# A change to a kernel

A Trainium2 kernel in Tile. Each change is traced through the code before it is run; then its result is given, and at the end why.

## The inputs

From the reference program:

~~~python
D_MODEL = 1024
BATCH = 1
SEQ = 2048
DEPTH = 1
GRID_W = 64
CTX_LEN = 256
N_MIXERS = 4
N_MOD = 6
EPS = 1e-6
FFN_HIDDEN = -(-8 * D_MODEL // (3 * 256)) * 256
GLA_HEADS = 4
GLA_QK = D_MODEL // 2
GLA_VD = D_MODEL
GLA_DK = GLA_QK // GLA_HEADS
GLA_DV = GLA_VD // GLA_HEADS
GLA_RANK = 16
GLA_GATE_NORM = 16.0
GLA_CHUNK = 64
GLA_IN = 2 * GLA_QK + GLA_VD + D_MODEL + 2 * GLA_RANK
HY_SHORT = 3
HY_BANDS = 16
HY_EMB = 1 + 2 * HY_BANDS
HY_FILTER_DIM = 64
HY_DECAY_TARGET = 1e-2
HY_FAST_DECAY = 0.3
HY_SLOW_DECAY = 1.5
ML_HEADS = 4
ML_INNER = 2 * D_MODEL
ML_DH = ML_INNER // ML_HEADS
ML_BLOCK = 4
ML_NBLOCKS = ML_INNER // ML_BLOCK
ML_CONV = 3
ML_CHUNK = 64
S5_GROUP = 16
S5_GROUPS = D_MODEL // S5_GROUP
S5_STATE = 64
S5_DT_MIN = 1e-3
S5_DT_MAX = 1e-1
N_GLA = (DEPTH + 3) // N_MIXERS
N_HY = (DEPTH + 2) // N_MIXERS
N_ML = (DEPTH + 1) // N_MIXERS
N_S5 = DEPTH // N_MIXERS
kernel_name = 'hybrid_gla_hyena_mlstm_s5_trunk'
~~~

The reference program's inputs, by name, type and shape:

~~~text
x: float32 [1, 2048, 1024]
c: float32 [1, 1024]
ctx: float32 [1, 256, 1024]
c_ctx: float32 [1024]
mod_w: float32 [1, 1024, 6144]
mod_b: float32 [1, 6144]
norm_g: float32 [1, 4, 1024]
ffn_w_in: float32 [1, 1024, 5632]
ffn_w_out: float32 [1, 2816, 1024]
gla_w_in: float32 [1, 1024, 3104]
gla_w_gate: float32 [1, 2, 16, 512]
gla_b_gate: float32 [1, 2, 512]
gla_norm_g: float32 [1, 256]
gla_w_out: float32 [1, 1024, 1024]
hy_w_in: float32 [0, 1024, 3072]
hy_conv_w: float32 [0, 3, 3072]
hy_conv_b: float32 [0, 3072]
hy_f_w1: float32 [0, 33, 64]
hy_f_b1: float32 [0, 64]
hy_f_w2: float32 [0, 64, 64]
hy_f_b2: float32 [0, 64]
hy_f_w3: float32 [0, 64, 2048]
hy_f_freq: float32 [0, 64]
hy_f_bias: float32 [0, 1024]
hy_w_out: float32 [0, 1024, 1024]
ml_w_in: float32 [0, 1024, 4096]
ml_conv_w: float32 [0, 3, 2048]
ml_conv_b: float32 [0, 2048]
ml_w_q: float32 [0, 512, 4, 4]
ml_w_k: float32 [0, 512, 4, 4]
ml_w_v: float32 [0, 512, 4, 4]
ml_w_gates: float32 [0, 2, 6144, 8]
ml_b_gates: float32 [0, 2, 8]
ml_norm_g: float32 [0, 2048]
ml_skip: float32 [0, 2048]
ml_w_out: float32 [0, 2048, 1024]
s5_lam_re: float32 [0, 2, 64, 64]
s5_lam_im: float32 [0, 2, 64, 64]
s5_log_dt: float32 [0, 2, 64]
s5_b_re: float32 [0, 64, 64, 16]
s5_b_im: float32 [0, 64, 64, 16]
s5_c_re: float32 [0, 64, 16, 64]
s5_c_im: float32 [0, 64, 16, 64]
s5_d: float32 [0, 1024]
s5_w_glu: float32 [0, 1024, 2048]
~~~

## The kernel

This version passes the check below. Parts that the changes do not touch are left out, as marked.

~~~python
from contextlib import ExitStack
import concourse.bass as bass
from concourse import mybir
from concourse.masks import make_identity
from concourse._compat import with_exitstack
F32 = mybir.dt.float32
F32R = mybir.dt.float32r
I32 = mybir.dt.int32
AF = mybir.ActivationFunctionType
ALU = mybir.AluOpType
PSUM = bass.MemoryType.PSUM
DRAM = bass.MemoryType.DRAM
D = 1024
S = 2048
SC = 256
F = 2816
H = 4
DK = 128
DV = 256
EPS = 1e-6
KT = D // 128
GT = 512
NG = S // GT
NC_ = S // 128
# ... lines 25 to 27 left out
def trunk(ctx, tc, x, cx, modw, cols, rows, consts, wqkr, wv, wglr, wgate, wout, w1, w2, out):
# ... lines 29 to 31 left out
    cst = ctx.enter_context(tc.tile_pool(name="cst", bufs=1))
    dram = ctx.enter_context(tc.tile_pool(name="dram", bufs=1, space=DRAM))
    q_d = [dram.tile([H, 128, GT], F32, name=f"q_d{g}") for g in range(NG)]
    k_d = [dram.tile([H, 128, GT], F32, name=f"k_d{g}") for g in range(NG + 1)]
    v_d = [dram.tile([4, 128, D], F32, name=f"v_d{g}") for g in range(NG + 1)]
    r_d = [dram.tile([KT, 128, GT], F32, name=f"r_d{g}") for g in range(NG)]
# ... lines 38 to 51 left out
    A_d = [dram.tile([1, D], F32, name=f"A_d{j}") for j in range(2)]
    lnDb = cst.tile([128, NC_ + 2, H, 2], F32, name="lnDb")
    fb = cst.tile([128, NC_, H], F32, name="fb")
    Tb = cst.tile([128, H, DV], F32, name="Tb")
    def split(src, hi, lo, e_hi="act"):
        if e_hi == "act":
            nc.scalar.copy(out=hi, in_=src)
        else:
            nc.vector.tensor_copy(out=hi, in_=src)
        nc.vector.tensor_sub(out=lo, in0=src, in1=hi.bitcast(F32))
    def rstd_of(pool, ss, n, width, tag):
        m = pool.tile([128, n], F32, name="m" + tag, tag="m" + tag, bufs=3)
        nc.gpsimd.tensor_scalar(out=m, in0=ss, scalar1=1.0 / width, scalar2=EPS, op0=ALU.mult, op1=ALU.add)
        rs = pool.tile([128, n], F32, name="r" + tag, tag="r" + tag, bufs=3)
        nc.gpsimd.tensor_tensor(out=rs, in0=m, in1=nhalf[:, 0:n], op=ALU.pow)
        return rs
    def mm3(ps, ahi, alo, bhi, blo, start, stop):
        nc.tensor.matmul(out=ps, lhsT=ahi, rhs=bhi, start=start, stop=False)
        nc.tensor.matmul(out=ps, lhsT=ahi, rhs=blo, start=False, stop=False)
        nc.tensor.matmul(out=ps, lhsT=alo, rhs=bhi, start=False, stop=stop)
    def norm_tile(pool, src, rtag):
        junk = pool.tile([128, D], F32, name="xh", tag="xh", bufs=4)
        ss = pool.tile([128, 1], F32, name="ss", tag="ss", bufs=3)
        nc.scalar.activation(out=junk, in_=src, func=AF.Square, accum_out=ss)
        rs = rstd_of(pool, ss, 1, float(D), rtag)
        nc.vector.tensor_scalar_mul(out=junk, in0=src, scalar1=rs[:, 0:1])
        return junk
    def transp_mod(psp, ptag, nb, xhs, k, dst, sc, sh):
        n = len(xhs)
        tp = psp.tile([128, 512], F32, name="tp", tag=ptag, bufs=nb)
        for t in range(n):
# ... lines 83 to 91 stand in the diff
            xt = hp.tile([128, D], F32, name="xt", tag="xt", bufs=2)
# ... lines 93 to 107 stand in the diff
        pm = [prop.tile([128, 512], F32, name=f"pm{n}") for n in range(3)]
        macc = [pro.tile([128, 512], F32, name=f"macc{a}") for a in range(2)]
        for k in range(KT):
            mw = pro.tile([128, 2048], F32, name="mw", tag="mw", bufs=4)
            for n in range(2):
                sync.dma_start(out=mw[:, 1024 * n:1024 * n + 1024], in_=modw[128 * k:128 * k + 128, 1024 * n:1024 * n + 1024])
            for n in range(3):
                nc.tensor.matmul(out=pm[n][0:2, :], lhsT=siluT[:, k, :], rhs=mw[:, 512 * n:512 * n + 512],
                                 start=(k == 0), stop=(k == KT - 1))
            for a in range(2):
                if k == 0:
                    nc.vector.tensor_scalar_mul(out=macc[a], in0=mw[:, 1536:2048], scalar1=silu[:, a, 0:1])
# ... lines 120 to 125 stand in the diff
        pmc = prop.tile([128, 16, 2], F32, name="pmc")
        pmd = prop.tile([128, 2, 4, 2], F32, name="pmd")
        for n in range(12):
            nc.tensor.transpose(out=pmc[:, n, :], in_=mrow[:, 128 * n:128 * n + 128], identity=ident[0:2, 0:2])
# ... lines 130 to 132 left out
        for a in range(2):
            nc.vector.tensor_add(out=mcol[:, a, 0, :], in0=pmc[:, 0:8, a], in1=col[:, 16:24])
            nc.vector.tensor_add(out=mcol[:, a, 1, 0:4], in0=pmc[:, 8:12, a], in1=col[:, 24:28])
            nc.vector.tensor_add(out=mcol[:, a, 1, 4:8], in0=pmd[:, a, :, 0], in1=col[:, 28:32])
# ... lines 137 to 143 stand in the diff
    wgl_hi = c1.tile([128, KT, 128], F32R, name="wgl_hi")
    wgl_lo = c1.tile([128, KT, 128], F32R, name="wgl_lo")
# ... lines 146 to 165 stand in the diff
            nc.vector.tensor_scalar_mul(out=t1[:, 0:512], in0=t1[:, 0:512], scalar1=col[:, 99:100])
# ... lines 167 to 174 stand in the diff
            transp_mod(ps1, "tp", 2, xhs, k, hf[:, 0:n], mcol[:, a, 1, k:k + 1], mcol[:, a, 0, k:k + 1])
            split(hf[:, 0:n], hi[k][:, 0:n], lo[k][:, 0:n], "dve")
        return hi, lo
    def load_w(src, tag, wpool, width=1024):
        nb = 5 if tag else 3
        w = wpool.tile([128, width], F32, name="wf" + tag, tag="wf" + tag, bufs=2)
        sync.dma_start(out=w, in_=src)
        hi = wpool.tile([128, width], F32R, name="whi" + tag, tag="whi" + tag, bufs=nb)
        lo = wpool.tile([128, width], F32R, name="wlo" + tag, tag="wlo" + tag, bufs=nb)
        split(w, hi, lo)
        return hi, lo
    ev = [0]
    def evac(dst, src):
        ev[0] += 1
        if ev[0] % 2:
            nc.scalar.copy(out=dst, in_=src)
        else:
            nc.vector.tensor_copy(out=dst, in_=src)
    def col_proj(src, h, n, dst):
        whi, wlo = load_w(src, "", wp)
        ps = ps1.tile([128, 512], F32, name="pj", tag="pj", bufs=2)
# ... lines 196 to 206 stand in the diff
        for t2 in range(2):
            t = 2 * tp + t2
            for k in range(KT):
                whi, wlo = pieces[k // 4]
# ... lines 211 to 217 stand in the diff
    def proj_glr(h, n, i):
        ps = ps1.tile([128, 512], F32, name="pj", tag="pj", bufs=2)
        for k in range(KT):
            mm3(ps[:, 0:n], wgl_hi[:, k, :], wgl_lo[:, k, :], h[0][k][:, 0:n], h[1][k][:, 0:n], k == 0, k == KT - 1)
        nc.vector.tensor_copy(out=glrS[i][0:96, 0:n], in_=ps[0:96, 0:n])
        nc.vector.tensor_sub(out=glrS[i][32:64, 0:n], in0=ps[32:64, 0:n], in1=glrS[i][32:64, 0:n].bitcast(F32))
    prev = {"lnDf": None}
    def gla_stages(g, i, c, first):
        is_ctx = g == NG
# ... lines 227 to 241 stand in the diff
                nc.tensor.matmul(out=pre, lhsT=glrS[i][:, 128 * c:128 * c + 128], rhs=wg[z], start=True, stop=True)
                ab = gp.tile([128, 512], F32, name="ab", tag="ab", bufs=2)
                nc.scalar.activation(out=ab, in_=pre, func=AF.Abs)
                nc.scalar.activation(out=ab, in_=ab, func=AF.Exp, scale=-1.0)
                nc.scalar.activation(out=ab, in_=ab, func=AF.Ln, bias=1.0)
                nc.vector.scalar_tensor_tensor(out=ab, in0=pre, scalar=0.0, in1=ab, op0=ALU.min, op1=ALU.subtract)
                ghi = gp.tile([128, 512], F32R, name="ghi", tag="ghi", bufs=2)
# ... lines 249 to 257 stand in the diff
                ghi, glo = e["g"][z]
                eq = gp.tile([128, H, 128], F32, name="eq", tag="eq", bufs=2) if not is_ctx else None
                ek = gp.tile([128, H, 128], F32, name="ek", tag="ek", bufs=2)
                lnD = gp.tile([128, H, 2], F32, name="lnDf", tag="lnDf", bufs=2) if z == 0 else lnDb[:, gc]
                last = 127 if z == 0 else 0
                for hh in range(2):
                    B = gtile([128, 2, 130], "B")
                    for h2 in range(2):
                        h = 2 * hh + h2
                        nc.tensor.matmul(out=B[:, h2, :], lhsT=ghi[:, 128 * h:128 * h + 128], rhs=Mz[z], start=True, stop=False)
                        nc.tensor.matmul(out=B[:, h2, :], lhsT=glo[:, 128 * h:128 * h + 128], rhs=Mz[z], start=False, stop=True)
                    hs = slice(2 * hh, 2 * hh + 2)
                    nc.scalar.activation(out=ek[:, hs, :], in_=B[:, :, 0:128], func=AF.Exp, scale=-1.0)
                    if not is_ctx:
                        nc.scalar.activation(out=eq[:, hs, :], in_=B[:, :, 0:128], func=AF.Exp)
                    nc.vector.tensor_copy(out=lnD[:, hs, 0:1], in_=B[:, :, 128:129])
                    nc.vector.tensor_copy(out=lnD[:, hs, 1:2], in_=B[:, :, last:last + 1])
                nc.vector.tensor_mul(out=ek, in0=e["kc"], in1=ek)
                e["ks"].append(ek)
                if not is_ctx:
                    nc.vector.scalar_tensor_tensor(out=eq, in0=e["qc"], scalar=DK ** -0.5, in1=eq, op0=ALU.mult, op1=ALU.mult)
                    e["qs"].append(eq)
                    if z == 1:
                        st.dma_start(out=qb_d[gc], in_=eq)
                if z == 0:
                    if prev["lnDf"] is not None:
                        fz = gp.tile([128, H], F32, name="fz", tag="fz", bufs=2)
                        nc.vector.tensor_add(out=fz, in0=prev["lnDf"][:, :, 1], in1=lnD[:, :, 0])
# ... lines 286 to 291 stand in the diff
                for z in range(2):
                    sc = gtile([128, H, 128], "sc")
                    for h in range(H):
                        nc.tensor.matmul(out=sc[:, h, :], lhsT=e["ks"][z][:, h, :], rhs=e["qs"][z][:, h, :], start=True, stop=True)
                    p = gp.tile([128, H, 128], F32, name=f"p{z}", tag="ab", bufs=2)
                    nc.vector.tensor_tensor(out=p.bitcast(I32), in0=sc.bitcast(I32),
                                            in1=mask[z].unsqueeze(1).to_broadcast([128, H, 128]), op=ALU.bitwise_and)
                    e["pm"].append(p)
            e["kt"] = []
            for z in range(2):
                kt = gtile([128, H, 128], "kt")
                for h in range(H):
                    nc.tensor.transpose(out=kt[:, h, :], in_=e["ks"][z][:, h, :], identity=ident)
                khi = gp.tile([128, H, 128], F32R, name="khi", tag="khi", bufs=2)
                klo = gp.tile([128, H, 128], F32R, name="klo", tag="klo", bufs=2)
                split(kt, khi, klo)
                e["kt"].append((khi, klo))
            if not is_ctx:
                nc.vector.tensor_add(out=e["pm"][0], in0=e["pm"][0], in1=e["pm"][1])
                e["phi"] = gp.tile([128, H, 128], F32R, name="phi", tag="phi", bufs=1)
                e["plo"] = gp.tile([128, H, 128], F32R, name="plo", tag="plo", bufs=1)
                split(e["pm"][0], e["phi"], e["plo"], "dve")
                e["qhi"] = gp.tile([128, H, 128], F32R, name="qhi", tag="qhi", bufs=1)
                e["qlo"] = gp.tile([128, H, 128], F32R, name="qlo", tag="qlo", bufs=1)
                split(e["qs"][0], e["qhi"], e["qlo"], "dve")
                e["shi"] = gp.tile([128, H, DV], F32R, name="shi", tag="shi", bufs=1)
                e["slo"] = gp.tile([128, H, DV], F32R, name="slo", tag="slo", bufs=1)
# ... lines 319 to 321 left out
                    nc.vector.scalar_tensor_tensor(out=e["slo"][:, h, :], in0=Tf[:, h, :], scalar=f,
                                                   in1=e["shi"][:, h, :].bitcast(F32), op0=ALU.mult, op1=ALU.subtract)
        def s3():
            vhi, vlo = e["vhi"], e["vlo"]
            for z in range(2):
# ... lines 327 to 348 left out
                if z == 1:
                    if is_ctx and c == 1:
                        fx = gp.tile([128, H], F32, name="fx", tag="fx", bufs=1)
                        nc.vector.tensor_add(out=fx, in0=lnDb[:, NC_ + 1, :, 1], in1=lnDb[:, NC_, :, 0])
                        nc.scalar.activation(out=fx, in_=fx, func=AF.Exp)
                        for h in range(H):
                            nc.vector.scalar_tensor_tensor(out=Tb[:, h, :], in0=ub[:, h, :], scalar=fx[:, h:h + 1],
                                                           in1=Tb[:, h, :], op0=ALU.mult, op1=ALU.add)
                    elif not is_ctx:
                        st.dma_start(out=ub_d[gc], in_=ub.rearrange("p h v -> p (h v)"))
            if is_ctx:
                return
            osb = gp.tile([128, H, DV], F32, name="osb", tag="osb", bufs=1)
            for hh in range(2):
                o = gtile([128, 2, DV], "o")
                for h2 in range(2):
                    h = 2 * hh + h2
                    vs = slice(DV * h, DV * h + DV)
                    mm3(o[:, h2, :], e["phi"][:, h, :], e["plo"][:, h, :], vhi[:, vs], vlo[:, vs], True, False)
                    mm3(o[:, h2, :], e["qhi"][:, h, :], e["qlo"][:, h, :], e["shi"][:, h, :], e["slo"][:, h, :], False, True)
                nc.scalar.copy(out=osb[:, 2 * hh:2 * hh + 2, :], in_=o)
# ... lines 370 to 387 stand in the diff
        us = []
        st8 = {}
        def accum(sg, k0):
            if k0 == 0:
                st8[sg] = mp.tile([128, D], F32, name="acc", tag="acc", bufs=1)
            acc = st8[sg]
            for k in range(k0, k0 + 1):
                mw = mp.tile([128, D], F32, name="xt", tag="xt", bufs=2)
                sync.dma_start(out=mw, in_=modw[128 * k:128 * k + 128, D * sg:D * sg + D])
                if k == 0:
                    nc.vector.tensor_scalar_mul(out=acc, in0=mw, scalar1=silu[:, 0, 0:1])
                else:
                    nc.vector.scalar_tensor_tensor(out=acc, in0=mw, scalar=silu[:, 0, k:k + 1], in1=acc,
                                                   op0=ALU.mult, op1=ALU.add)
        def finish(sg):
            acc = st8[sg]
            if sg in (2, 5):
                j = 0 if sg == 2 else 1
                b1 = mp.tile([128, D], F32, name="xt", tag="xt", bufs=2)
                sync.dma_start(out=b1, in_=rows[2 * j:2 * j + 1, :].to_broadcast([128, D]))
                for n in range(2):
                    ps = ps1.tile([128, 512], F32, name="pj", tag="pj", bufs=2)
                    nc.tensor.matmul(out=ps, lhsT=ones, rhs=acc[:, 512 * n:512 * n + 512], start=True, stop=True)
                    nc.vector.tensor_add(out=b1[:, 512 * n:512 * n + 512], in0=ps, in1=b1[:, 512 * n:512 * n + 512])
                b2 = mp.tile([128, D], F32, name="xt", tag="xt", bufs=2)
                sync.dma_start(out=b2, in_=rows[2 * j + 1:2 * j + 2, :].to_broadcast([128, D]))
                nc.vector.tensor_mul(out=b1, in0=b1, in1=b2)
                st.dma_start(out=A_d[j], in_=b1[0:1, :])
            else:
                ps = ps1.tile([128, KT, 2], F32, name="pj", tag="pj", bufs=2)
                for k in range(KT):
                    nc.tensor.matmul(out=ps[:, k, :], lhsT=acc[:, 128 * k:128 * k + 128], rhs=ones[:, 0:2], start=True, stop=True)
                nc.vector.tensor_add(out=mcol[:, 2, sg - 3, :], in0=ps[:, :, 0], in1=col[:, 16 + 8 * sg:24 + 8 * sg])
                if sg == 4:
                    nc.vector.scalar_tensor_tensor(out=mcol[:, 2, 1, :], in0=mcol[:, 2, 1, :], scalar=1.0,
                                                   in1=col[:, 80:88], op0=ALU.add, op1=ALU.mult)
        for sg in (2, 3, 4, 5):
            for k0 in range(KT):
# ... lines 426 to 440 stand in the diff
        pu = proj_units(g, h, GT)
        nq = 17
        extra = {}
        xh_n = []
        if g + 1 < NG:
            for t in range(4):
                extra[18 + t] = lambda t=t: xh_n.extend(norm_rows(x[GT * (g + 1) + 128 * t:GT * (g + 1) + 128 * t + 128, :], 1))
# ... lines 448 to 498 stand in the diff
            qb = sp.tile([128, H, 128], F32, name="qb2", tag="qb2", bufs=2)
# ... lines 500 to 508 stand in the diff
                f = fb[:, gc, h:h + 1]
                nc.scalar.activation(out=shi[:, h, :], in_=Tb[:, h, :], func=AF.Copy, scale=f)
                nc.vector.scalar_tensor_tensor(out=slo[:, h, :], in0=Tb[:, h, :], scalar=f, in1=shi[:, h, :].bitcast(F32),
                                               op0=ALU.mult, op1=ALU.subtract)
            for h in range(H):
                nc.vector.scalar_tensor_tensor(out=Tb[:, h, :], in0=Tb[:, h, :], scalar=fb[:, gc, h:h + 1], in1=ub[:, h, :],
                                               op0=ALU.mult, op1=ALU.add)
            qhi = sp.tile([128, H, 128], F32R, name="qhi2", tag="qhi2", bufs=2)
            qlo = sp.tile([128, H, 128], F32R, name="qlo2", tag="qlo2", bufs=2)
            split(qb, qhi, qlo, "dve")
            e["q"], e["s"] = (qhi, qlo), (shi, slo)
        def b1():
            (qhi, qlo), (shi, slo), op = e["q"], e["s"], e["op"]
            ss = sp.tile([128, H], F32, name="ssh", tag="ssh", bufs=3)
            on = sp.tile([128, H, DV], F32, name="on", tag="on", bufs=2)
            for hh in range(2):
                o = ps2.tile([128, 2, DV], F32, name="o2", tag="pa", bufs=4)
                for h2 in range(2):
                    h = 2 * hh + h2
                    mm3(o[:, h2, :], qhi[:, h, :], qlo[:, h, :], shi[:, h, :], slo[:, h, :], True, True)
                hs = slice(2 * hh, 2 * hh + 2)
                nc.vector.tensor_add(out=op[:, hs, :], in0=o, in1=op[:, hs, :])
                for h2 in range(2):
                    h = 2 * hh + h2
                    nc.scalar.activation(out=on[:, h, :], in_=op[:, h, :], func=AF.Square, accum_out=ss[:, h:h + 1])
# ... lines 534 to 551 stand in the diff
                                                   op0=ALU.mult, op1=ALU.mult)
                split(rt[:, ks, :], ohi[:, ks, :], olo[:, ks, :], "dve")
            e["o"] = (ohi, olo)
        def b3(n):
            ohi, olo = e["o"]
            if n == 0:
                e["y"] = sq.tile([128, D], F32, name="y2", tag="y2", bufs=2)
# ... lines 559 to 567 stand in the diff
            y, ss2, pys = e["y"], e["ss2"], e["py"]
            xt = sq.tile([128, D], F32, name="xt2", tag="xt2", bufs=2)
            sync.dma_start(out=xt, in_=x[128 * gc:128 * gc + 128, :])
            sst = sq.tile([128, 1], F32, name="sst", tag="sst", bufs=2)
            nc.gpsimd.tensor_tensor(out=sst, in0=ss2[:, 0:1], in1=ss2[:, 1:2], op=ALU.add)
            rs = rstd_of(sq, sst, 1, float(D), "y")
            for n in range(2):
                ns = slice(512 * n, 512 * n + 512)
                nc.vector.scalar_tensor_tensor(out=y[:, ns], in0=pys[n], scalar=rs[:, 0:1], in1=A2[:, ns],
                                               op0=ALU.mult, op1=ALU.mult)
# ... lines 578 to 584 stand in the diff
            transp_mod(ps2, "pa", 4, xhs, k, hf, mcol[:, 2, 1, k:k + 1], mcol[:, 2, 0, k:k + 1])
            st.dma_start(out=h2_d[g][k], in_=hf)
# ... lines 587 to 601 stand in the diff
        bk[i][3](0)
        if i + 1 < NC_:
            bk[i + 1][2]()
        if i + 2 < NC_:
            bk[i + 2][1]()
        bk[i][3](1)
        if i + 3 < NC_:
            bk[i + 3][0]()
        for _ in range(4):
            if pend:
                pend.pop(0)()
# ... lines 613 to 638 stand in the diff
                pg = ps3.tile([128, 512], F32, name="pg", tag="pgu", bufs=4)
                pu = ps3.tile([128, 512], F32, name="pu", tag="pgu", bufs=4)
                for j, ps in enumerate((pg, pu)):
                    whi, wlo = load_w(w1[2 * f + j], "", w3)
                    for k in range(KT):
# ... lines 644 to 660 stand in the diff
                    mm3(po[t], a[0][:, ts], a[1][:, ts], w[0], w[1], f == f0, f == f1 - 1)
                nt = 4
                for f in fs[:-nt]:
# ... lines 664 to 667 left out
                for t in range(4):
                    for f, w in zip(fs[-nt:], ws):
                        mm_out(f, t, w)
                    if pi == 0:
                        nc.scalar.copy(out=y[t][:, ns], in_=po[t])
                    else:
                        nc.vector.tensor_add(out=y[t][:, ns], in0=y[t][:, ns], in1=po[t])
# ... lines 675 to 702 stand in the diff
    import numpy as np
    f = np.float32
    a = {}
    a["x"] = np.ascontiguousarray(i["x"][0])
    a["cx"] = np.ascontiguousarray(i["ctx"][0])
# ... lines 708 to 717 left out
    a["rows"] = np.ascontiguousarray(np.stack([mb[2 * D:3 * D], ng[1], mb[5 * D:6 * D], ng[3]]))
    t = np.arange(128)
    tp = t[:, None]
    cs = np.zeros((128, 516), f)
    cs[:, 0:128] = -(tp <= t[None]).astype(f)
# ... lines 723 to 749 left out
def kernel(**inputs):
# ... lines 751 to 757 left out
    args = [nc.dram_tensor(n, arrays[n].shape, mybir.dt.from_np(arrays[n].dtype), kind="ExternalInput").ap()
            for n in _ORDER]
    args.append(nc.dram_tensor("out_0_dram", (S, D), F32, kind="ExternalOutput").ap())
# ... lines 761 to 764 left out
~~~

## The check

Each version is built for the chip and then run in the instruction-level simulator with its race detector on. The run must end, and the outputs must be finite and agree with the reference within bounds. A version can fail by a data race, a semaphore race, a deadlock, NaN or inf, wrong values, a read of memory that it has not written, or a refusal by the build. The simulator fills memory that was never written with NaN and refuses most reads of bytes that still belong to an earlier tile. Tile gives a tile its slot at its first write; tiles of one tag take their slots in the order in which the code first writes them, while other ready work may be reordered; a deadlock over slots is found when the kernel is built. The race detector takes semaphore waits and drains, with what follows from them, as order. Queue order serves between TensorE's matmuls and transposes, except in the row-tile case below; on another engine it does not order a compute instruction's write after an earlier compute instruction's read, whatever the distance. It also counts as data races, when nothing orders them, two engines on one PSUM bank and 32-partition quadrant, reads included; two matmuls from different row tiles of one tiling mode into one bank and quadrant; and two Pool instructions in which different Q7 cores both read or both write the same 16 partitions, the cores being counted from each operand's start partition. A wait on an engine's compute instruction covers its earlier compute instructions. Most reads of SBUF or PSUM bytes last written under another tensor's name are refused, padding included.

## Change 1, to the kernel above

~~~diff
--- before.py
+++ after.py
@@ -83,9 +83,11 @@
             nc.tensor.transpose(out=tp[:, 128 * t:128 * t + 128], in_=xhs[t][:, 128 * k:128 * k + 128], identity=ident)
         nc.scalar.activation(out=dst, in_=tp[:, 0:128 * n], func=AF.Identity, scale=sc, bias=sh)
     p1 = ExitStack()
+    p1t = ExitStack()
+    hk = p1t.enter_context(tc.tile_pool(name="hk", bufs=2, side="right"))
+    wp = p1t.enter_context(tc.tile_pool(name="wp", bufs=2, side="right"))
     c1 = p1.enter_context(tc.tile_pool(name="c1", bufs=1))
     hp = p1.enter_context(tc.tile_pool(name="hp", bufs=2))
-    wp = p1.enter_context(tc.tile_pool(name="wp", bufs=2))
     def norm_rows(src, nt):
         xhs = []
         for t in range(nt):
@@ -93,15 +95,12 @@
             sync.dma_start(out=xt, in_=src[128 * t:128 * t + 128, :])
             xhs.append(norm_tile(hp, xt, "a"))
         return xhs
-    xh_ctx = norm_rows(cx, SC // 128)
-    none16 = cst.tile([128, 16], F32, name="none16")
-    nc.gpsimd.memset(none16, -1.0)
     silu = cst.tile([128, 2, KT], F32, name="silu")
     sil = silu.rearrange("p a k -> p (a k)")
     nc.scalar.preload_act_table_set("natural_log_exp_and_others")
     nc.scalar.activation(out=sil, in_=col[:, 0:16], func=AF.Exp, scale=-1.0)
     nc.vector.tensor_scalar_add(out=sil, in0=sil, scalar1=1.0)
-    nc.gpsimd.tensor_tensor(out=sil, in0=sil, in1=none16, op=ALU.pow)
+    nc.vector.reciprocal(out=sil, in_=sil)
     nc.vector.tensor_mul(out=sil, in0=sil, in1=col[:, 0:16])
     siluT = silu.rearrange("p a k -> p k a")
     with tc.tile_pool(name="pro", bufs=1) as pro, tc.tile_pool(name="prop", bufs=1, space=PSUM) as prop:
@@ -120,6 +119,8 @@
                 else:
                     nc.vector.scalar_tensor_tensor(out=macc[a], in0=mw[:, 1536:2048], scalar=silu[:, a, k:k + 1], in1=macc[a],
                                                    op0=ALU.mult, op1=ALU.add)
+            if k == 4:
+                xh_ctx = norm_rows(cx, SC // 128)
         mrow = pro.tile([2, 1536], F32, name="mrow")
         for n in range(3):
             nc.scalar.copy(out=mrow[:, 512 * n:512 * n + 512], in_=pm[n][0:2, :])
@@ -137,7 +138,8 @@
             nc.vector.scalar_tensor_tensor(out=mcol[:, a, 1, :], in0=mcol[:, a, 1, :], scalar=1.0, in1=col[:, 64:72],
                                            op0=ALU.add, op1=ALU.mult)
     gp = p1.enter_context(tc.tile_pool(name="gp", bufs=1, reuse_waits="tile"))
-    ps1 = p1.enter_context(tc.tile_pool(name="ps1", bufs=1, space=PSUM, reuse_waits="tile"))
+    ps1 = p1t.enter_context(tc.tile_pool(name="ps1", bufs=1, space=PSUM, reuse_waits="tile"))
+    psg = p1.enter_context(tc.tile_pool(name="psg", bufs=1, space=PSUM, reuse_waits="tile", side="right"))
     mask = [c1.tile([128, 128], I32, name=f"mask{z}") for z in range(2)]
     Mz = [c1.tile([128, 130], F32R, name=f"Mz{z}") for z in range(2)]
     Tf = gp.tile([128, H, DV], F32, name="Tf")
@@ -146,20 +148,20 @@
     glrS = [c1.tile([128, GT], F32R, name=f"glrS{i}") for i in range(2)]
     wg = [c1.tile([128, 512], F32R, name=f"wg{z}") for z in range(2)]
     def load_consts():
-        ctf = hp.tile([128, D], F32, name="ctf", tag="xh", bufs=4)
+        ctf = hp.tile([128, D], F32, name="ctf", tag="xt", bufs=2)
         sync.dma_start(out=ctf[:, 0:516], in_=consts)
         for z in range(2):
             nc.vector.tensor_copy(out=mask[z], in_=ctf[:, 128 * z:128 * z + 128])
             nc.vector.tensor_copy(out=Mz[z], in_=ctf[:, 256 + 130 * z:256 + 130 * z + 130])
         lo = wgl_lo.rearrange("p k m -> p (k m)")
-        t0 = hp.tile([128, D], F32, name="t0", tag="xh", bufs=4)
+        t0 = hp.tile([128, D], F32, name="t0", tag="xt", bufs=2)
         sync.dma_start(out=t0, in_=wglr)
         split(t0, wgl_hi.rearrange("p k m -> p (k m)"), lo)
         for i in range(2):
             nc.vector.tensor_copy(out=glrS[i].rearrange("p (a b) -> p a b", b=128),
                                   in_=ones.unsqueeze(1).to_broadcast([128, 4, 128]))
         for z in range(2):
-            t1 = hp.tile([128, D], F32, name="t1", tag="xh", bufs=4)
+            t1 = hp.tile([128, D], F32, name="t1", tag="xt", bufs=2)
             sync.dma_start(out=t1[:, 0:512], in_=wgate[z])
             nc.vector.tensor_copy(out=wg[z], in_=t1[:, 0:512])
             nc.vector.tensor_sub(out=t1[:, 0:512], in0=t1[:, 0:512], in1=wg[z].bitcast(F32))
@@ -167,8 +169,8 @@
             nc.vector.scalar_tensor_tensor(out=wg[z], in0=wg[z].bitcast(F32), scalar=col[:, 98:99], in1=t1[:, 0:512],
                                            op0=ALU.mult, op1=ALU.add)
     def make_h(xhs, nt, a):
-        hi = [hp.tile([128, GT], F32R, name="hhi", tag="hhi", bufs=10) for k in range(KT)]
-        lo = [hp.tile([128, GT], F32R, name="hlo", tag="hlo", bufs=10) for k in range(KT)]
+        hi = [hk.tile([128, GT], F32R, name="hhi", tag="hhi", bufs=10) for k in range(KT)]
+        lo = [hk.tile([128, GT], F32R, name="hlo", tag="hlo", bufs=10) for k in range(KT)]
         n = 128 * nt
         for k in range(KT):
             hf = hp.tile([128, GT], F32, name="hf", tag="hf", bufs=2)
@@ -196,11 +198,11 @@
         for k in range(KT):
             mm3(ps[:, 0:n], whi[:, 128 * k:128 * k + 128], wlo[:, 128 * k:128 * k + 128], h[0][k][:, 0:n], h[1][k][:, 0:n],
                 k == 0, k == KT - 1)
-        sb = hp.tile([128, GT], F32, name="stg", tag="stg", bufs=2)
+        sb = hk.tile([128, GT], F32, name="stg", tag="stg", bufs=2)
         evac(sb[:, 0:n], ps[:, 0:n])
         st.dma_start(out=dst, in_=sb[:, 0:n])
     def proj_v(h, g, dq, tp, cache):
-        if dq not in cache:
+        if dq not in cache or g == NG - 1:
             cache[dq] = [load_w(wv[dq, kh], "", wp) for kh in range(2)]
         pieces = cache[dq]
         ps = ps1.tile([128, 2, 256], F32, name="pj", tag="pj", bufs=2)
@@ -211,7 +213,7 @@
                 ks = slice(256 * (k % 4), 256 * (k % 4) + 256)
                 mm3(ps[:, t2, :], h[0][k][:, 128 * t:128 * t + 128], h[1][k][:, 128 * t:128 * t + 128],
                     whi[:, ks], wlo[:, ks], k == 0, k == KT - 1)
-        sb = hp.tile([128, 2, 256], F32, name="stg", tag="stg", bufs=2)
+        sb = hk.tile([128, 2, 256], F32, name="stg", tag="stg", bufs=2)
         evac(sb, ps)
         for t2 in range(2):
             st.dma_start(out=v_d[g][2 * tp + t2, :, 256 * dq:256 * dq + 256], in_=sb[:, t2, :])
@@ -227,15 +229,15 @@
         gc = (NC_ + c) if is_ctx else 4 * g + c
         e = {}
         def gtile(shape, name):
-            return ps1.tile(shape, F32, name=name, tag="ga", bufs=4)
+            return psg.tile(shape, F32, name=name, tag="ga", bufs=4)
         def s0():
             e["kc"] = gp.tile([128, H, 128], F32, name="kc", tag="kc", bufs=1)
             sync.dma_start(out=e["kc"], in_=k_d[g][:, :, 128 * c:128 * c + 128].rearrange("h p t -> p h t"))
             if not is_ctx:
                 e["qc"] = gp.tile([128, H, 128], F32, name="qc", tag="qc", bufs=1)
                 sync.dma_start(out=e["qc"], in_=q_d[g][:, :, 128 * c:128 * c + 128].rearrange("h p t -> p h t"))
-            vc = gp.tile([128, D], F32, name="vc", tag="vc", bufs=1)
-            sync.dma_start(out=vc, in_=v_d[g][c])
+            e["vc"] = gp.tile([128, D], F32, name="vc", tag="vc", bufs=1)
+            sync.dma_start(out=e["vc"], in_=v_d[g][c])
             e["g"] = []
             for z in range(2):
                 pre = gtile([128, 512], "pre")
@@ -249,9 +251,6 @@
                 glo = gp.tile([128, 512], F32R, name="glo", tag="glo", bufs=2)
                 split(ab, ghi, glo, "dve")
                 e["g"].append((ghi, glo))
-            e["vhi"] = gp.tile([128, D], F32R, name="vhi", tag="vhi", bufs=1)
-            e["vlo"] = gp.tile([128, D], F32R, name="vlo", tag="vlo", bufs=1)
-            split(vc, e["vhi"], e["vlo"])
         def s1():
             e["ks"], e["qs"] = [], []
             for z in range(2):
@@ -286,6 +285,9 @@
                         nc.scalar.activation(out=fz, in_=fz, func=AF.Exp)
                         e["fz"] = fz
                     prev["lnDf"] = lnD
+            e["vhi"] = gp.tile([128, D], F32R, name="vhi", tag="vhi", bufs=1)
+            e["vlo"] = gp.tile([128, D], F32R, name="vlo", tag="vlo", bufs=1)
+            split(e["vc"], e["vhi"], e["vlo"])
         def s2():
             e["pm"] = []
             if not is_ctx:
@@ -370,18 +372,30 @@
             st.dma_start(out=op_d[gc], in_=osb.rearrange("p h v -> p (h v)"))
         return [s0, s1, s2, s3]
     def proj_units(g, h, n):
-        u = [lambda: proj_glr(h, n, 1 if g == NG else g % 2)]
+        u = []
+        glr = lambda: proj_glr(h, n, 1 if g == NG else g % 2)
+        if g != NG:
+            u.append(glr)
         cache = {}
         for hd in range(H):
             u.append(lambda hd=hd: col_proj(wqkr[4 + hd], h, n, k_d[g][hd][:, 0:n]))
-        for dq in range(4):
-            for tp in range(n // 256):
-                u.append(lambda dq=dq, tp=tp: proj_v(h, g, dq, tp, cache))
+        uq = [lambda hd=hd: col_proj(wqkr[hd], h, n, q_d[g][hd]) for hd in range(H)]
+        if g == NG - 1:
+            u += uq
+            for tp in range(2):
+                for dq in range(4):
+                    u.append(lambda dq=dq, tp=tp: proj_v(h, g, dq, tp, cache))
+        else:
+            for dq in range(4):
+                for tp in range(n // 256):
+                    u.append(lambda dq=dq, tp=tp: proj_v(h, g, dq, tp, cache))
+            if g != NG:
+                u += uq
         if g != NG:
-            for hd in range(H):
-                u.append(lambda hd=hd: col_proj(wqkr[hd], h, n, q_d[g][hd]))
             for j in range(KT):
                 u.append(lambda j=j: col_proj(wqkr[8 + j], h, GT, r_d[g][j]))
+        else:
+            u.append(glr)
         return u
     def mod_units():
         mp = hp
@@ -426,15 +440,19 @@
                 us.append(lambda sg=sg, k0=k0: accum(sg, k0))
             us.append(lambda sg=sg: finish(sg))
         return us
-    load_consts()
     h = make_h(xh_ctx, SC // 128, 1)
-    hn = [make_h(norm_rows(x[0:GT, :], 4), 4, 0)]
-    for u in proj_units(NG, h, SC):
+    pu = proj_units(NG, h, SC)
+    for i, u in enumerate(pu):
+        if i == 6:
+            hn = [make_h(norm_rows(x[0:GT, :], 4), 4, 0)]
+        if i == 6:
+            load_consts()
         u()
     stages = []
     for c in range(2):
         stages += gla_stages(NG, 1, c, c == 0)
     gaps = (2, 1, 2, 1)
+    LAST_AT = 13
     mu = []
     for g in range(NG):
         h = hn[0]
@@ -448,51 +466,70 @@
         if g == 1:
             mu = mod_units()
         wait = 0
+        last = g == NG - 1
+        if last:
+            tail = pu[-3:]
+            pu = pu[:-3]
         for i, u in enumerate(pu):
             u()
-            if i + 1 == nq:
+            if not last and i + 1 == nq:
                 for c in range(4):
                     stages += gla_stages(g, g % 2, c, False)
             if i in extra:
                 extra[i]()
             if mu and i >= 1:
                 mu.pop(0)()
-            left = len(pu) - 1 - i
-            if g == NG - 1 and i + 1 >= nq:
-                for _ in range(2):
-                    if stages:
+            if last:
+                if i + 1 >= LAST_AT:
+                    while stages:
                         stages.pop(0)()
+                    for f in slots.get(i + 1 - LAST_AT, ()):
+                        f()
+                elif stages:
+                    stages.pop(0)()
             else:
                 wait -= 1
                 if stages and wait <= 0:
                     ph = (len(stages) - 1) % 4
                     stages.pop(0)()
                     wait = gaps[3 - ph]
+            if g == NG - 2 and i + 1 == len(pu):
+                slots = {}
+                for c in range(4):
+                    for z, f in enumerate(gla_stages(g + 1, (g + 1) % 2, c, False)):
+                        slots.setdefault(2 * c + z, []).append(f)
         if g + 1 < NG:
             hn[0] = make_h(xh_n, 4, 0)
-    for f in stages:
-        f()
+    p1.close()
     nc.vector.tensor_add(out=fb[:, 0:NC_ - 1, :], in0=lnDb[:, 1:NC_, :, 1], in1=lnDb[:, 0:NC_ - 1, :, 0])
     nc.vector.tensor_add(out=fb[:, NC_ - 1, :], in0=lnDb[:, NC_, :, 1], in1=lnDb[:, NC_ - 1, :, 0])
     fbf = fb.rearrange("p c h -> p (c h)")
     nc.scalar.activation(out=fbf, in_=fbf, func=AF.Exp)
-    p1.close()
     p2 = ExitStack()
+    p2t = ExitStack()
     sp = p2.enter_context(tc.tile_pool(name="sp", bufs=2, reuse_waits="tile"))
     c2 = p2.enter_context(tc.tile_pool(name="c2", bufs=1, reuse_waits="tile"))
-    sq = p2.enter_context(tc.tile_pool(name="sq", bufs=2, reuse_waits="tile"))
-    ps2 = p2.enter_context(tc.tile_pool(name="ps2", bufs=1, space=PSUM, reuse_waits="tile"))
-    A2 = sq.tile([128, D], F32, name="A2", tag="A2", bufs=1)
-    wo_hi = c2.tile([128, KT, D], F32R, name="wo_hi")
-    wo_lo = c2.tile([128, KT, D], F32R, name="wo_lo")
-    def load_wo():
-        sync.dma_start(out=A2, in_=A_d[0].to_broadcast([128, D]))
-        for k in range(KT):
-            w = sq.tile([128, D], F32, name="wof", tag="xt2", bufs=2)
+    ps2 = p2t.enter_context(tc.tile_pool(name="ps2", bufs=1, space=PSUM, reuse_waits="tile", side="right"))
+    wo = {}
+    def load_wo(ks, pool, spool):
+        for k in ks:
+            wo[k] = [pool.tile([128, D], F32R, name=f"wo_{n}{k}") for n in ("hi", "lo")]
+        for k in ks:
+            w = spool.tile([128, D], F32, name="wof", tag="xt2", bufs=2)
             sync.dma_start(out=w, in_=wout[128 * k:128 * k + 128, :])
-            split(w, wo_hi[:, k, :], wo_lo[:, k, :])
+            split(w, *wo[k])
     def back(gc):
         e = {}
+        def rload():
+            rt = sp.tile([128, KT, 128], F32, name="rt", tag="rt", bufs=3)
+            src = r_d[gc // 4][:, :, 128 * (gc % 4):128 * (gc % 4) + 128].rearrange("k p t -> p k t")
+            nh = 1 if gc < NC_ - 2 else 2
+            w = KT // nh
+            for z in range(nh):
+                sync.dma_start(out=rt[:, w * z:w * z + w, :], in_=src[:, w * z:w * z + w, :])
+                if nh > 1:
+                    nc.scalar.activation(out=rt[:, w * z:w * z + w, :], in_=rt[:, w * z:w * z + w, :], func=AF.Silu)
+            e["rt"] = rt
         def b0():
             ub = sp.tile([128, H, DV], F32, name="ub2", tag="ub2", bufs=2)
             sync.dma_start(out=ub.rearrange("p h v -> p (h v)"), in_=ub_d[gc])
@@ -500,9 +537,9 @@
             sync.dma_start(out=qb, in_=qb_d[gc])
             op = sp.tile([128, H, DV], F32, name="op2", tag="op2", bufs=4)
             sync.dma_start(out=op.rearrange("p h v -> p (h v)"), in_=op_d[gc])
-            rt = sp.tile([128, KT, 128], F32, name="rt", tag="rt", bufs=3)
-            e["dma"] = sync.dma_start(out=rt, in_=r_d[gc // 4][:, :, 128 * (gc % 4):128 * (gc % 4) + 128].rearrange("k p t -> p k t"))
-            e["op"], e["rt"] = op, rt
+            e["op"] = op
+            if gc < NC_ - 2:
+                rload()
             shi = sp.tile([128, H, DV], F32R, name="shi2", tag="shi2", bufs=2)
             slo = sp.tile([128, H, DV], F32R, name="slo2", tag="slo2", bufs=2)
             for h in range(H):
@@ -534,18 +571,19 @@
             rs = rstd_of(sp, ss, H, float(DV), "h")
             for h in range(H):
                 nc.vector.tensor_scalar_mul(out=on[:, h, :], in0=op[:, h, :], scalar1=rs[:, h:h + 1])
-            nc.scalar.activation(out=e["rt"], in_=e["rt"], func=AF.Silu)
             e["on"] = on
+            if gc < NC_ - 2:
+                nc.scalar.activation(out=e["rt"], in_=e["rt"], func=AF.Silu)
         def b2():
             on, rt = e["on"], e["rt"]
-            ohi = sq.tile([128, KT, 128], F32R, name="ohi", tag="ohi", bufs=2)
-            olo = sq.tile([128, KT, 128], F32R, name="olo", tag="olo", bufs=2)
+            ohi = (c2 if gc % 2 else c2b).tile([128, KT, 128], F32R, name="ohi", tag="ohi", bufs=1)
+            olo = (c2 if gc % 2 else c2b).tile([128, KT, 128], F32R, name="olo", tag="olo", bufs=1)
             for kh in range(2):
+                ks = slice(4 * kh, 4 * kh + 4)
                 tp = ps2.tile([128, 4, 128], F32, name="tp2", tag="pa", bufs=4)
                 for k4 in range(4):
                     k = 4 * kh + k4
                     nc.tensor.transpose(out=tp[:, k4, :], in_=on[:, k // 2, 128 * (k % 2):128 * (k % 2) + 128], identity=ident)
-                ks = slice(4 * kh, 4 * kh + 4)
                 for j in range(2):
                     nc.vector.scalar_tensor_tensor(out=rt[:, 4 * kh + j:4 * kh + 4:2, :], in0=tp[:, j:4:2, :],
                                                    scalar=col[:, 96 + j:97 + j], in1=rt[:, 4 * kh + j:4 * kh + 4:2, :],
@@ -559,9 +597,9 @@
                 e["ss2"] = sq.tile([128, 2], F32, name="ss2", tag="ss2", bufs=2)
                 e["py"] = []
             ns = slice(512 * n, 512 * n + 512)
-            py = ps2.tile([128, 512], F32, name="py", tag="py", bufs=4)
+            py = ps2y.tile([128, 512], F32, name="py", tag="py", bufs=4)
             for k in range(KT):
-                mm3(py, ohi[:, k, :], olo[:, k, :], wo_hi[:, k, ns], wo_lo[:, k, ns], k == 0, k == KT - 1)
+                mm3(py, ohi[:, k, :], olo[:, k, :], wo[k][0][:, ns], wo[k][1][:, ns], k == 0, k == KT - 1)
             nc.scalar.activation(out=e["y"][:, ns], in_=py, func=AF.Square, accum_out=e["ss2"][:, n:n + 1])
             e["py"].append(py)
         def b4(xhs):
@@ -578,7 +616,7 @@
             (nc.vector if gc == 0 else nc.gpsimd).tensor_tensor(out=y, in0=y, in1=xt, op=ALU.add)
             st.dma_start(out=l1_d[gc], in_=y)
             xhs.append(norm_tile(sq, y, "b"))
-        return [b0, b1, b2, b3, b4, e]
+        return [b0, b1, b2, b3, b4, rload]
     def h2_units(g, xhs):
         def one(k):
             hf = sq.tile([128, GT], F32, name="hf2", tag="hf2", bufs=2)
@@ -587,15 +625,25 @@
         return [lambda k=k: one(k) for k in range(KT)]
     order = list(range(NC_ - 1, -1, -1))
     bk = [back(gc) for gc in order]
-    with tc.high_priority():
-        bk[0][0]()
-        bk[0][1]()
-        bk[0][2]()
+    bk[0][0]()
+    load_wo(range(0, 4), c2, c2)
+    tail[0]()
+    bk[0][1]()
     bk[1][0]()
+    tail[1]()
     bk[1][1]()
-    with tc.issue_after(bk[0][5]["dma"].ins if hasattr(bk[0][5]["dma"], "ins") else bk[0][5]["dma"]):
-        load_wo()
     bk[2][0]()
+    tail[2]()
+    bk[0][5]()
+    bk[1][5]()
+    p1t.close()
+    sq = p2t.enter_context(tc.tile_pool(name="sq", bufs=2, reuse_waits="tile", side="right"))
+    c2b = p2.enter_context(tc.tile_pool(name="c2b", bufs=1, reuse_waits="tile", side="right"))
+    ps2y = p2.enter_context(tc.tile_pool(name="ps2y", bufs=1, space=PSUM, reuse_waits="tile"))
+    load_wo(range(4, KT), c2b, sq)
+    A2 = sq.tile([128, D], F32, name="A2", tag="A2", bufs=1)
+    sync.dma_start(out=A2, in_=A_d[0].to_broadcast([128, D]))
+    bk[0][2]()
     pend = []
     xhs = {g: [] for g in range(NG)}
     for i, gc in enumerate(order):
@@ -613,26 +661,33 @@
         bk[i][4](xhs[gc // 4])
         if gc % 4 == 0:
             pend += h2_units(gc // 4, xhs[gc // 4][::-1])
-    for f in pend:
-        f()
     p2.close()
     p3 = ExitStack()
     w3 = p3.enter_context(tc.tile_pool(name="w3", bufs=2, reuse_waits="tile"))
-    h3 = p3.enter_context(tc.tile_pool(name="h3", bufs=2, reuse_waits="tile"))
+    h3a = p3.enter_context(tc.tile_pool(name="h3a", bufs=1, reuse_waits="tile"))
+    a3 = p3.enter_context(tc.tile_pool(name="a3", bufs=1, reuse_waits="tile"))
     w4 = p3.enter_context(tc.tile_pool(name="w4", bufs=2, reuse_waits="tile"))
-    a3 = p3.enter_context(tc.tile_pool(name="a3", bufs=1, reuse_waits="tile"))
-    ps3o = p3.enter_context(tc.tile_pool(name="ps3o", bufs=1, space=PSUM, reuse_waits="tile"))
+    r3 = {}
+    def open_rest():
+        for u in pend:
+            u()
+        p2t.close()
+        r3["h"] = p3.enter_context(tc.tile_pool(name="h3b", bufs=1, reuse_waits="tile", side="right"))
+        r3["y"] = p3.enter_context(tc.tile_pool(name="y3p", bufs=1, reuse_waits="tile", side="right"))
+        r3["ps"] = p3.enter_context(tc.tile_pool(name="ps3o", bufs=1, space=PSUM, reuse_waits="tile", side="right"))
+        r3["A5"] = r3["y"].tile([128, D], F32, name="A5", tag="A5", bufs=1)
+        sync.dma_start(out=r3["A5"], in_=A_d[1].to_broadcast([128, D]))
     ps3 = p3.enter_context(tc.tile_pool(name="ps3", bufs=1, space=PSUM, reuse_waits="tile"))
     def load_h2(g):
-        hl = h3.tile([128, KT, 2, GT], F32R, name="h2hl", tag="h2hl", bufs=2)
+        hl = (h3a if g % 2 else r3["h"]).tile([128, KT, 2, GT], F32R, name="h2hl", tag="h2hl", bufs=1)
         for k in range(KT):
-            hf = w3.tile([128, GT], F32, name="h2f", tag="h2f", bufs=2)
+            hf = (w3.tile([128, GT], F32, name="h2f", tag="sg", bufs=2) if g == NG - 1 and k % 2 else
+                  w3.tile([128, GT], F32, name="h2f", tag="h2f", bufs=2))
             sync.dma_start(out=hf, in_=h2_d[g][k])
-            split(hf, hl[:, k, 0, :], hl[:, k, 1, :], "dve")
+            split(hf, hl[:, k, 0, :], hl[:, k, 1, :], "act" if g == NG - 1 and k % 2 else "dve")
         return hl[:, :, 0, :], hl[:, :, 1, :]
     def ffn_group(g, h2):
-        y = [a3.tile([128, D], F32, name="y3", tag="y3", bufs=4) for t in range(4)]
-        ss = {}
+        y, ss, nxt = [], {}, None
         for pi, (f0, f1) in enumerate(F_PARTS):
             acts = []
             for f in range(f0, f1):
@@ -644,17 +699,27 @@
                         ks = slice(128 * k, 128 * k + 128)
                         mm3(ps, whi[:, ks], wlo[:, ks], h2[0][:, k, :], h2[1][:, k, :], k == 0, k == KT - 1)
                 alo = a3.tile([128, GT], F32R, name="alo", tag="alo", bufs=9)
-                sg = a3.tile([128, GT], F32, name="sg", tag="sg", bufs=2)
+                sg = w3.tile([128, GT], F32, name="sg", tag="sg", bufs=2)
                 nc.scalar.activation(out=sg, in_=pg, func=AF.Silu)
                 nc.vector.tensor_mul(out=sg, in0=sg, in1=pu)
                 ahi = a3.tile([128, GT], F32R, name="ahi", tag="ahi", bufs=9)
                 split(sg, ahi, alo)
                 acts.append((ahi, alo))
+                if g == NG - 1:
+                    for _ in range(4):
+                        if pend:
+                            pend.pop(0)()
+                if f == 2:
+                    if g == NG - 1:
+                        open_rest()
+                    if g > 0:
+                        nxt = load_h2(g - 1)
+                    y += [r3["y"].tile([128, D], F32, name="y3", tag="y3", bufs=4) for t in range(4)]
             last = pi == len(F_PARTS) - 1
             fs = list(range(f0, f1))
             for n in range(2):
                 ns = slice(512 * n, 512 * n + 512)
-                po = [ps3o.tile([128, 512], F32, name="po", tag="po", bufs=4) for t in range(4)]
+                po = [r3["ps"].tile([128, 512], F32, name="po", tag="po", bufs=4) for t in range(4)]
                 def mm_out(f, t, w):
                     ts = slice(128 * t, 128 * t + 128)
                     a = acts[f - f0]
@@ -675,28 +740,24 @@
                     if last:
                         if n == 0:
                             ss[t] = a3.tile([128, 3], F32, name="ss3", tag="ss3", bufs=5)
-                        junk = a3.tile([128, GT], F32, name="junk", tag="sg", bufs=2)
+                        junk = w3.tile([128, GT], F32, name="junk", tag="sg", bufs=2)
                         nc.scalar.activation(out=junk, in_=y[t][:, ns], func=AF.Square, accum_out=ss[t][:, n:n + 1])
-                        nc.vector.tensor_mul(out=y[t][:, ns], in0=y[t][:, ns], in1=A5[:, ns])
+                        nc.vector.tensor_mul(out=y[t][:, ns], in0=y[t][:, ns], in1=r3["A5"][:, ns])
                         if n == 1:
                             gc = 4 * g + t
-                            l1 = a3.tile([128, D], F32, name="l13", tag="l13", bufs=2)
+                            l1 = r3["y"].tile([128, D], F32, name="l13", tag="l13", bufs=2)
                             sync.dma_start(out=l1, in_=l1_d[gc])
                             nc.gpsimd.tensor_tensor(out=ss[t][:, 2:3], in0=ss[t][:, 0:1], in1=ss[t][:, 1:2], op=ALU.add)
                             rs = rstd_of(a3, ss[t][:, 2:3], 1, float(D), "z")
-                            ot = a3.tile([128, D], F32, name="ot", tag="ot", bufs=2)
+                            ot = r3["y"].tile([128, D], F32, name="ot", tag="ot", bufs=2)
                             nc.vector.scalar_tensor_tensor(out=ot, in0=y[t], scalar=rs[:, 0:1], in1=l1,
                                                            op0=ALU.mult, op1=ALU.add)
                             st.dma_start(out=out[128 * gc:128 * gc + 128, :], in_=ot)
+        return nxt
     with tc.high_priority():
-        h2n = load_h2(NG - 1)
-    A5 = h3.tile([128, D], F32, name="A5", tag="A5", bufs=1)
-    sync.dma_start(out=A5, in_=A_d[1].to_broadcast([128, D]))
+        h2 = load_h2(NG - 1)
     for g in range(NG - 1, -1, -1):
-        h2 = h2n
-        if g > 0:
-            h2n = load_h2(g - 1)
-        ffn_group(g, h2)
+        h2 = ffn_group(g, h2)
     p3.close()
 _ORDER = ["x", "cx", "modw", "cols", "rows", "consts", "wqkr", "wv", "wglr", "wgate", "wout", "w1", "w2"]
 def _layout(i):
~~~

### Trace

1. Hunks in diff order.
- a. New stack `p1t`, with pools `hk` and `wp` on the right side.
- b. `none16` removed; Pool `pow` replaced by `nc.vector.reciprocal`; `xh_ctx` moved into the prologue loop at `k == 4`.
- c. `ps1` joins `p1t`; new PSUM pool `psg` takes tag `ga`.
- d. `ctf`, `t0`, `t1` move from tag `xh` (4 slots) to `xt` (2 slots).
- e. `hhi`, `hlo`, `stg` move to `hk`; `proj_v` reloads weights when `g == 3`.
- f. The `vhi`/`vlo` split moves from `s0` to `s1`.
- g. `proj_units` reordered; for the context `glr` comes last.
- h. `load_consts` and the `make_h` of `x[0:GT]` move to `i == 6`.
- i. Last group: `tail`, `slots`, `LAST_AT`; the trailing stage flush is removed.
- j. Phase 2: `wo` per k, `rload`, `ohi`/`olo` split over `c2`/`c2b`, `ps2y`, `tail` interleaved.
- k. Phase 3: `open_rest`, pools opened late, `pend` run inside the FFN, tag `sg` in `w3`.

2. Prologue. `sil = 1/(1+exp(-x))`, then times x, gives the same SiLU. The fp32 SBUF reciprocal is legal on VectorE. `xh_ctx` takes 2 of the 4 `xh` slots and does not need `silu`. No fault here.

3. Context loop, n = 256. `pu` holds 4 k projections, 4 `proj_v` (one `tp`) and `glr`, so 9 units with `glr` at i = 8.
- `load_consts` at i = 6 writes `wgl_hi/lo` and fills `glrS` with ones before `proj_glr` at i = 8.
- Does `hhi` (10 slots) deadlock? The context `h` holds 8 tiles. The `make_h` at i = 6 writes 8 more; new tiles 2..7 need slots 0..5 of the context `h`, last read by units 6, 7 and 8.
- In the passing code this `make_h` precedes all the context units, so the same dependency existed and needed reordering of ready work. The question is whether units 6..8 depend on the blocked work through tag order.
- Units 6..8 use `whi`, `pj`, `stg` and `load_consts`. `load_consts` uses `xt`, whose earlier tiles from `norm_rows(x[0:GT])` are freed by `norm_tile`.
- Those four `norm_tile` calls need 4 `xh` slots, free once the context `make_h` has read `xh_ctx`.
- Had `ctf` stayed on `xh`, it would wait on the blocked `make_h`. `tag="xt"` removes that cycle.

4. Stage count for g < 3. `pu` has 1+4+8+4+8 = 25 units, and gaps (2,1,2,1) give 4 pops per 6 units.
- g = 0: the 8 context stages pop at i = 0,2,3,5,6,8,9,11. 16 stages arrive at i = 16, with `wait` negative. Pops at 16,18,19,21,22,24 leave 10.
- g = 1: `wait = 0` and len 10, so ph = 1 and the first gap is `gaps[2]` = 2. Pops at 0,2,3,5,6,8,9,11,12,14 drain all 10, and 10 are left again at the end.
- g = 2 repeats this and leaves 10.
- g = 3: `pu[:-3]` has 22 units. One pop per unit from i = 0 drains the 10 by i = 9, and `while stages` catches any remainder.
- `slots` keys are 2c+z, 0..9, run at i = 12..21. All 16 stages are emitted, so the removed flush loses nothing.

5. Data for the last group. Order: `glr` at 0, k at 1..4, q at 5..8, v `tp=0` at 9..12, v `tp=1` at 13..16.
- `s0(c=0)` runs after unit 12, when `v_d[3][0..1]` is complete. `s0(c=2)` is slot 4, i = 16, just after the last `tp=1` unit.
- `or g == NG - 1` reloads `whi` (3 slots), so no cached weight is held across other loads.
- `glrS[1]` is rewritten at i = 0 of g = 3, while leftover g = 2 stages read `glrS[0]`. No read precedes its write.

6. Overlapped stages. Within a slot the older chunk comes first: slot 2 is `s2(0), s0(1)`, slot 3 is `s3(0), s1(1)`.
- `vhi` (1 slot): `s1(1)` writes after `s3(0)` reads, which the move to `s1` secures.
- `kc`, `qc`, `vc`, `ghi` are consumed in `s1(c)` before `s0(c+1)`.
- `ek`/`eq` are consumed in `s2(c)` before `s1(c+1)`.
- `ab`: the `p` tiles are split within `s2`, before the `ab` of `s0(c+1)`.
- `fz` has 2 slots, and `s3(c)` precedes `s2(c+1)`, which keeps the `Tf` order. Lines 327 to 348 are left out.

7. `mod_units` has 4·9 = 36 units. 24 pop in g = 1 and 12 in g = 2, since `mu` is reassigned only at g = 1. `A_d` and `mcol[:, 2]` are complete before use.

8. PSUM banks, against the 8 banks that the Trainium skill, "PSUM — Partial Sum Buffer", gives.
- Phase 1: `tp` 2 + `pj` 2 + `ga` 4 = 8.
- After `p1.close()`: `ps1` 4 + `ps2` (`pa`) 4 = 8.
- After `p1t.close()`: `pa` 4 + `py` 4 = 8.
- After `p2.close()`: `pa` 4 + `pgu` 4 = 8.
- After `open_rest`: `pgu` 4 + `po` 4 = 8.

9. `rt` reads. `tail` writes `r_d[3][5..7]`. Chunks 15 and 14 load through `bk[0][5]`, `bk[1][5]` after `tail[2]`, with Silu applied there per half.
- `bk[2][0]()` is gc = 13. Since 13 < 14, `b0` calls `rload()` with `src = r_d[3][:, :, 128:256]`, all 8 k.
- The emission order is `bk[2][0]()` then `tail[2]()`. `tail[2]` is `col_proj(wqkr[15], h, GT, r_d[3][7])`.
- The DMA reading `r_d[3][7][:, 128:256]` is therefore traced before the only write of `r_d[3][7]`.
- Dependencies follow trace order, so the store becomes a write after that read and waits for it. The read sees never-written DRAM on every schedule.
- The guard `gc < NC_ - 2` defers only chunks 15 and 14. Chunk 13 lies in group 3 as well (13 // 4 = 3), and `bk[2][5]` is never called.
- `rt[:, 7, :]` of chunk 13 comes from unwritten bytes. It would pass through Silu, `ohi`, `py` and `y` into rows 1664..1791 of the output.

10. Remaining places.
- `rt` slots: chunks 13, 15, 14 take the 3 slots; chunk 12 waits on chunk 13's slot or on chunk 15's, which `bk[0][2]` has already freed.
- `ohi` alternates by parity: `b2(i+1)` uses the other pool while `b3(1)` of i reads. `b2(i+2)` follows `b3(1)` of i.
- Pool closing order: `p2.close()` closes `c2b` (right side) while `sq`, opened before it, stays open, which is stack order. On the PSUM right side `ps2` opens after `psg` closes.
- `wo[0..3]` in `c2`, `wo[4..7]` in `c2b`, all written before the first `b3`.
- `pend`: the 8 units of g = 0 run at f = 0 and 1, before `p2t.close()`. `f == 2` occurs in one part only; `F_PARTS` is left out.
- SBUF totals cannot be formed in full from the printed lines. The tightest moment is `hk` 44 KiB + `wp` 32 KiB + `sp` about 72 KiB + `c2` 48 KiB, near 196 KiB plus `cst`, against about 208 KiB usable. The size of `cst` is partly in left-out lines, so the sum stays open.

11. Weighing. A build refusal for space is possible but not shown. The read of `r_d[3][7]` by chunk 13 before `tail[2]` is certain on every schedule and ordered, so it is not a race. It surfaces either as a refused read of unwritten memory or as the NaN fill reaching the output. The fault itself is the read of never-written DRAM, and that is the forecast.

Verdict before the run: it reads memory that it has not written, or goes out of bounds (chance of passing: 7 in 100).

### Result

The version produced NaN or inf.

~~~text
NonfiniteError: r_d3_77 has 16384 nan elements, 12.5%
~~~

## Trying a fix

Step 9 found it. The name `r_d3_77` points to `r_d[3]`, and 16384 = 128·128 is one k block of the 8·128·128 = 131072 elements of chunk 13's load, hence 12.5%. `bk[2][0]()` has to follow `tail[2]()`; behind both `rload` calls, `rt` also keeps chunk order.

~~~diff
--- before.py
+++ after.py
@@ -633,8 +633,8 @@
     tail[1]()
     bk[1][1]()
-    bk[2][0]()
     tail[2]()
     bk[0][5]()
     bk[1][5]()
+    bk[2][0]()
     p1t.close()
     sq = p2t.enter_context(tc.tile_pool(name="sq", bufs=2, reuse_waits="tile", side="right"))
~~~

All eight blocks of `r_d[3]` are now written before any chunk of group 3 loads them. The `rt` slots go to chunks 15, 14, 13, and chunk 12 reuses chunk 15's after `bk[0][2]`. The `Tb` chain and the counts of `ub2`, `qb2` and `shi2` stay as they were, and no space is added. What remains is a changed schedule, which may upset a slot wait, or a second fault that the NaN hid. Chance of passing: 83 in 100.

The patched version passed the check.

The run confirms that the reorder cures the fault; a chip has not run it. Every load of `r_d[3]` is now traced after `tail[2]()`. Given up is the emission of chunk 13's other loads and its `Tb` update ahead of `tail[2]`; the deferral of the tail units stays. No run tested whether the placement behind `bk[0][5]()` and `bk[1][5]()` matters.

## Why change 1 failed

In Tile a read depends only on writes traced before it, so a load traced ahead of its producer does not wait for that producer's store.

In the original kernel the same load was safe because every `col_proj` into `r_d` was emitted before `p1.close()`.

A chip would be harmed too (not run): the load would fetch whatever HBM held, and that would gate rows 1664..1791.

The trace in hindsight. Step 9 decided it. Step 11 left open how the fault would surface, and the message reports the NaN in the DRAM tile itself, before any value reached the output. One claim of step 10 is false: the moment it calls the tightest is not, since after `p1t.close()` the pools `sq` (about 40 KiB) and `c2b` (40 KiB) replace `hk` and `wp` (76 KiB) beside `sp` and `c2`, which gives about 201 KiB against 196. This did not bear on the fault. The failing version built, and so did the patched version, which settles the space doubt of steps 10 and 11 and the slot deadlock question of step 3. Step 6 rested partly on the left-out body of `s3`, and step 10 on the unprinted `F_PARTS` and `cst` sizes. The passing run shows no second fault.

To carry over. When producer units are deferred into a later phase and interleaved with its consumers, list every consumer of the deferred buffer by index and confirm that each is emitted after every deferred write of the bytes that it reads. A guard such as `gc < NC_ - 2` may cover fewer chunks than share that buffer.
